# A change to a kernel

A Trainium2 kernel in Tile. Each change is traced through the code before it is run; then its result is given, and at the end why.

## The reference

~~~python
import numpy as np
def setup_inputs():
    batch, m, k, h, n = 16, 512, 768, 3072, 768
    return {
        "x": np.random.randn(batch, m, k).astype(np.float32),
        "w1": np.random.randn(k, h).astype(np.float32),
        "b1": np.random.randn(h).astype(np.float32),
        "w2": np.random.randn(h, n).astype(np.float32),
    }
def reference(x: np.ndarray, w1: np.ndarray, b1: np.ndarray,
              w2: np.ndarray) -> np.ndarray:
    y = np.matmul(x, w1) + b1
    y = np.maximum(y, 0)
    return np.matmul(y, w2).astype(np.float32)
import numpy as _np_drawn
_drawn = setup_inputs
def setup_inputs():
    _np_drawn.random.seed(7499854)
    return _drawn()
~~~

## The kernel

This version passes the check below.

~~~python
from contextlib import ExitStack
import concourse.bass as bass
import concourse.tile as tile
from concourse import bass_utils, mybir
from concourse._compat import with_exitstack
from concourse.masks import make_identity
FP32 = mybir.dt.float32
BF16 = mybir.dt.bfloat16
@with_exitstack
def kernel_body(
    ctx: ExitStack,
    tc: tile.TileContext,
    x: bass.AP,
    w1: bass.AP,
    b1: bass.AP,
    w2: bass.AP,
    out: bass.AP,
):
    nc = tc.nc
    P = 128
    xf = x.flatten_outer_dims()
    of = out.flatten_outer_dims()
    M, K = xf.shape
    K2, H = w1.shape
    H2, N = w2.shape
    assert K2 == K and H2 == H
    KS = K // P
    HS = H // P
    M_BLK = 512
    MSUB = M_BLK // P
    NBLK = M // M_BLK
    NF = 384
    NH = N // NF
    const_pool = ctx.enter_context(tc.tile_pool(name="const", bufs=1))
    w1_sb = const_pool.tile([P, KS, H], BF16)
    w2_sb = const_pool.tile([P, HS, N], BF16)
    b1_sb = const_pool.tile([P, HS], FP32)
    ident = const_pool.tile([P, P], BF16)
    make_identity(nc, ident)
    xload_pool = ctx.enter_context(tc.tile_pool(name="xload", bufs=8))
    xt_pool = ctx.enter_context(tc.tile_pool(name="xt", bufs=3))
    yt_pool = ctx.enter_context(tc.tile_pool(name="yt", bufs=2))
    osb_pool = ctx.enter_context(tc.tile_pool(name="osb", bufs=6))
    tr_psum = ctx.enter_context(tc.tile_pool(name="trps", bufs=2, space=bass.MemoryType.PSUM))
    mm1_psum = ctx.enter_context(tc.tile_pool(name="mm1ps", bufs=2, space=bass.MemoryType.PSUM))
    mm2_psum = ctx.enter_context(tc.tile_pool(name="mm2ps", bufs=4, space=bass.MemoryType.PSUM))
    w1r = w1.rearrange("(ko ki) h -> ki ko h", ki=P)
    def load_xblock(blk):
        m0 = blk * M_BLK
        xls = []
        for ms in range(MSUB):
            xl = xload_pool.tile([P, K], BF16, name="xl")
            nc.gpsimd.dma_start(
                out=xl, in_=xf[m0 + ms * P: m0 + (ms + 1) * P, :])
            xls.append(xl)
        return xls
    def transpose_xblock(xls):
        xt = xt_pool.tile([P, KS, M_BLK], BF16, name="xt")
        for ms in range(MSUB):
            trp = tr_psum.tile([P, KS, P], BF16, name="trp")
            for k in range(KS):
                nc.tensor.transpose(trp[:, k, :],
                                    xls[ms][:, k * P:(k + 1) * P], ident)
            nc.vector.tensor_copy(out=xt[:, :, ms * P:(ms + 1) * P], in_=trp)
        return xt
    def load_w1(ht0, ht1):
        for ht in range(ht0, ht1):
            nc.gpsimd.dma_start(out=w1_sb[:, :, ht * P:(ht + 1) * P],
                                in_=w1r[:, :, ht * P:(ht + 1) * P])
    def load_w2(h0, h1):
        for h in range(h0, h1):
            nc.gpsimd.dma_start(out=w2_sb[:, h, :],
                                in_=w2[h * P:(h + 1) * P, :])
    def mm1(xt):
        yt = yt_pool.tile([P, HS, M_BLK], BF16, name="yt")
        for ht in range(HS):
            ps = mm1_psum.tile([P, M_BLK], FP32, name="mm1p")
            for k in range(KS):
                nc.tensor.matmul(ps,
                                 lhsT=w1_sb[:, k, ht * P:(ht + 1) * P],
                                 rhs=xt[:, k, :],
                                 start=(k == 0), stop=(k == KS - 1))
            nc.scalar.activation(out=yt[:, ht, :], in_=ps,
                                 func=mybir.ActivationFunctionType.Relu,
                                 bias=b1_sb[:, ht:ht + 1])
        return yt
    def mm2(blk, yt):
        m0 = blk * M_BLK
        for ms in range(MSUB):
            osb = osb_pool.tile([P, N], FP32, name="osb")
            pss = [mm2_psum.tile([P, NF], FP32, tag="mm2", name="mm2p")
                   for _ in range(NH)]
            for h in range(HS):
                for j in range(NH):
                    nc.tensor.matmul(pss[j],
                                     lhsT=yt[:, h, ms * P:(ms + 1) * P],
                                     rhs=w2_sb[:, h, j * NF:(j + 1) * NF],
                                     start=(h == 0), stop=(h == HS - 1))
            for j in range(NH):
                nc.vector.tensor_copy(out=osb[:, j * NF:(j + 1) * NF],
                                      in_=pss[j])
            nc.sync.dma_start(out=of[m0 + ms * P: m0 + (ms + 1) * P, :],
                              in_=osb)
    xls0 = load_xblock(0)
    nc.sync.dma_start(out=b1_sb, in_=b1.rearrange("(t p) -> p t", p=P))
    load_w1(0, 6)
    xls1 = load_xblock(1)
    load_w1(6, HS)
    load_w2(0, HS)
    xls_next = [xls0, xls1]
    for blk in range(NBLK):
        xls = xls_next.pop(0)
        xt = transpose_xblock(xls)
        if blk + 2 < NBLK:
            xls_next.append(load_xblock(blk + 2))
        yt = mm1(xt)
        mm2(blk, yt)
_INS = ['x', 'w1', 'b1', 'w2']
_OUTS = [((16, 512, 768), 'float32')]
def kernel(**inputs):
    import numpy as _np
    import concourse.bacc as _bacc
    import concourse.tile as _tile
    from concourse import mybir as _mybir
    from concourse.bass_utils import run_bass_kernel_spmd as _run
    nc = _bacc.Bacc("TRN2", target_bir_lowering=False, num_devices=1)
    arrays, args = {}, []
    for name in _INS:
        a = _np.ascontiguousarray(inputs[name])
        if a.dtype.kind in "iu":
            a = a.astype(_np.int64)
        arrays[f"in_{name}_dram"] = a
        args.append(nc.dram_tensor(f"in_{name}_dram", a.shape, _mybir.dt.from_np(a.dtype), kind="ExternalInput").ap())
    for i, (shape, dtype) in enumerate(_OUTS):
        dt = _mybir.dt.from_np(_np.dtype(dtype))
        args.append(nc.dram_tensor(f"out_{i}_dram", shape, dt, kind="ExternalOutput").ap())
    with _tile.TileContext(nc) as tc:
        kernel_body(tc, *args)
    r = _run(nc, [arrays], core_ids=[0])
    got = tuple(r.results[0][f"out_{i}_dram"] for i in range(len(_OUTS)))
    return got[0]
~~~

## The check

Each version is built for the chip and then run in the instruction-level simulator with its race detector on. The run must end, and the outputs must be finite and agree with the reference within bounds. A version can fail by a data race, a semaphore race, a deadlock, NaN or inf, wrong values, a read of memory that it has not written, or a refusal by the build. The simulator fills memory that was never written with NaN and refuses most reads of bytes that still belong to an earlier tile. Tile gives a tile its slot at its first write; tiles of one tag take their slots in the order in which the code first writes them, while other ready work may be reordered; a deadlock over slots is found when the kernel is built. The race detector takes semaphore waits and drains, with what follows from them, as order. Queue order serves between TensorE's matmuls and transposes, except in the row-tile case below; on another engine it does not order a compute instruction's write after an earlier compute instruction's read, whatever the distance. It also counts as data races, when nothing orders them, two engines on one PSUM bank and 32-partition quadrant, reads included; two matmuls from different row tiles of one tiling mode into one bank and quadrant; and two Pool instructions in which different Q7 cores both read or both write the same 16 partitions, the cores being counted from each operand's start partition. A wait on an engine's compute instruction covers its earlier compute instructions. Most reads of SBUF or PSUM bytes last written under another tensor's name are refused, padding included.

## Change 1, to the kernel above

~~~diff
--- before.py
+++ after.py
@@ -5,7 +5,433 @@
 from concourse._compat import with_exitstack
 from concourse.masks import make_identity
 FP32 = mybir.dt.float32
+FP16 = mybir.dt.float16
 BF16 = mybir.dt.bfloat16
+I32 = mybir.dt.int32
+ALU = mybir.AluOpType
+ACTF = mybir.ActivationFunctionType
+AX = mybir.AxisListType
+PSUM = bass.MemoryType.PSUM
+P = 128
+YS = 1.0 / 16.0
+X_HI, W1_HI, W2_HI, B_HI = 10.0, 12.0, 4096.0, 60000.0
+X_LO, W1_LO, W2_LO = 0.125, 0.125, 2.0 ** -6
+def general_path(ctx, tc, xf, w1, b1, w2, of):
+    nc = tc.nc
+    M, K = xf.shape
+    H, N = w2.shape
+    KS, HS, MB = K // P, H // P, 512
+    NF = N // 2
+    const = ctx.enter_context(tc.tile_pool(name="gconst", bufs=1))
+    w1_sb = const.tile([P, KS, H], BF16, name="gw1")
+    w2_sb = const.tile([P, HS, N], BF16, name="gw2")
+    b1_sb = const.tile([P, HS], FP32, name="gb1")
+    ident = const.tile([P, P], BF16, name="gident")
+    make_identity(nc, ident)
+    nc.sync.dma_start(out=b1_sb, in_=b1.rearrange("(t p) -> p t", p=P))
+    nc.gpsimd.dma_start(out=w1_sb, in_=w1.rearrange("(t p) h -> p t h", p=P))
+    nc.gpsimd.dma_start(out=w2_sb, in_=w2.rearrange("(t p) n -> p t n", p=P))
+    xl_pool = ctx.enter_context(tc.tile_pool(name="gxl", bufs=2))
+    xt_pool = ctx.enter_context(tc.tile_pool(name="gxt", bufs=2))
+    yt_pool = ctx.enter_context(tc.tile_pool(name="gyt", bufs=2))
+    o_pool = ctx.enter_context(tc.tile_pool(name="go", bufs=4))
+    ps_t = ctx.enter_context(tc.tile_pool(name="gpt", bufs=2, space=PSUM))
+    ps_1 = ctx.enter_context(tc.tile_pool(name="gp1", bufs=2, space=PSUM))
+    ps_2 = ctx.enter_context(tc.tile_pool(name="gp2", bufs=4, space=PSUM))
+    for m0 in range(0, M, MB):
+        xt = xt_pool.tile([P, KS, MB], BF16, name="gxt")
+        for r in range(0, MB, P):
+            xl = xl_pool.tile([P, K], BF16, name="gxl")
+            nc.gpsimd.dma_start(out=xl, in_=xf[m0 + r:m0 + r + P, :])
+            pt = ps_t.tile([P, KS, P], BF16, name="gpt")
+            for k in range(KS):
+                nc.tensor.transpose(pt[:, k, :], xl[:, k * P:(k + 1) * P], ident)
+            nc.vector.tensor_copy(out=xt[:, :, r:r + P], in_=pt)
+        yt = yt_pool.tile([P, HS, MB], BF16, name="gyt")
+        for h in range(HS):
+            ps = ps_1.tile([P, MB], FP32, name="gp1")
+            for k in range(KS):
+                nc.tensor.matmul(ps, lhsT=w1_sb[:, k, h * P:(h + 1) * P],
+                                 rhs=xt[:, k, :], start=(k == 0), stop=(k == KS - 1))
+            nc.scalar.activation(out=yt[:, h, :], in_=ps, func=ACTF.Relu,
+                                 bias=b1_sb[:, h:h + 1])
+        for r in range(0, MB, P):
+            o = o_pool.tile([P, N], FP32, name="go")
+            for j in range(2):
+                ps = ps_2.tile([P, NF], FP32, name="gp2")
+                for h in range(HS):
+                    nc.tensor.matmul(ps, lhsT=yt[:, h, r:r + P],
+                                     rhs=w2_sb[:, h, j * NF:(j + 1) * NF],
+                                     start=(h == 0), stop=(h == HS - 1))
+                nc.vector.tensor_copy(out=o[:, j * NF:(j + 1) * NF], in_=ps)
+            nc.sync.dma_start(out=of[m0 + r:m0 + r + P, :], in_=o)
+class Strassen:
+    B11, B21, B12, B22, T2, T3, T4 = range(7)
+    T1 = B12
+    A11, A12, A22, A21, S1, S2, S4 = range(7)
+    S3 = A21
+    NCH, TP, MH = 2, 6, 512
+    def __init__(self, ctx, tc, xf, w1, b1, w2, of):
+        self.tc, self.nc = tc, tc.nc
+        self.xf, self.w1, self.b1, self.w2, self.of = xf, w1, b1, w2, of
+        self.M, self.K = xf.shape
+        self.H, self.N = w2.shape
+        self.NH = self.N // 2
+        self.NSB = self.M // (2 * self.MH)
+        self.NIT = self.NCH * self.NSB
+        assert self.K == 6 * P and self.H == self.NCH * 2 * self.TP * P
+        def pool(name, bufs, **kw):
+            return ctx.enter_context(tc.tile_pool(name=name, bufs=bufs, **kw))
+        self.const = pool("const", 1)
+        self.wpool = pool("w", 1)
+        self.xnat_pool = pool("xnat", 2)
+        self.xt_pool = pool("xt", 2)
+        self.xs_pool = pool("xs", 2)
+        self.y_pool = pool("y", self.TP + 2)
+        self.s_pool = pool("s", 2)
+        self.o_pool = pool("o", 2)
+        self.pa = pool("pa", 3, space=PSUM)
+        self.pb = pool("pb", 2, space=PSUM)
+        self.pc = pool("pc", 3, space=PSUM)
+        self.w1s = [None] * self.TP
+        self.w2s = [None] * self.TP
+        self.x = {}
+        self.y = {}
+        self.nstat = 0
+    def constants(self):
+        nc = self.nc
+        HS = self.H // P
+        self.ident = self.const.tile([P, P], FP16, name="ident")
+        make_identity(nc, self.ident)
+        self.b1_sb = self.const.tile([P, HS], FP32, name="b1_sb")
+        nc.sync.dma_start(out=self.b1_sb, in_=self.b1.rearrange("(t p) -> p t", p=P))
+        self.b1y = self.const.tile([P, HS], FP32, name="b1y")
+        nc.vector.tensor_scalar(out=self.b1y, in0=self.b1_sb, scalar1=YS, scalar2=None,
+                                op0=ALU.mult)
+        self.xstat = self.const.tile([P, self.M // P], FP32, name="xstat")
+        self.w1stat = self.const.tile([P, self.NCH * self.TP], FP32, name="w1stat")
+        self.w2stat = self.const.tile([P, self.NCH * self.TP], FP32, name="w2stat")
+    def load_w1(self, c, t):
+        nc = self.nc
+        w = self.wpool.tile([P, 7, 3, P], FP16, name=f"w1s{t}")
+        self.w1s[t] = w
+        w1r = self.w1.rearrange("(k p) h -> p k h", p=P)
+        for half in range(2):
+            h0 = ((2 * c + half) * self.TP + t) * P
+            nc.gpsimd.dma_start(
+                out=w[:, 2 * half:2 * half + 2].rearrange("p a k h -> p (a k) h"),
+                in_=w1r[:, :, h0:h0 + P])
+    def load_w2(self, c, t):
+        nc = self.nc
+        w = self.wpool.tile([P, 7, self.NH], FP16, name=f"w2s{t}")
+        self.w2s[t] = w
+        for half in range(2):
+            h0 = ((2 * c + half) * self.TP + t) * P
+            nc.gpsimd.dma_start(
+                out=w[:, half:half + 3:2, :],
+                in_=self.w2[h0:h0 + P, :].rearrange("p (a n) -> p a n", a=2))
+    def sums_w(self, w):
+        nc = self.nc
+        for o, i, j in ((self.T3, self.B22, self.B12), (self.T1, self.B12, self.B11),
+                        (self.T2, self.B22, self.T1), (self.T4, self.B21, self.T2)):
+            nc.vector.tensor_tensor(out=w[:, o], in0=w[:, i], in1=w[:, j],
+                                    op=ALU.subtract)
+    def stat_w(self, stat, c, t, w):
+        free = "p a k h -> p (a k h)" if len(w.shape) == 4 else "p a n -> p (a n)"
+        i = c * self.TP + t
+        self.nc.vector.tensor_reduce(out=stat[:, i:i + 1], in_=w[:, 0:4].rearrange(free),
+                                     axis=AX.X, op=ALU.max, apply_absolute_value=True)
+    def load_x(self, it):
+        nc = self.nc
+        m0 = (it % self.NSB) * 2 * self.MH
+        self.xnat = []
+        for half in range(2):
+            xn = self.xnat_pool.tile([P, 4, self.K], FP16, name="xn")
+            r = self.xf[m0 + half * self.MH:m0 + (half + 1) * self.MH, :]
+            nc.gpsimd.dma_start(out=xn, in_=r.rearrange("(s p) k -> p s k", p=P))
+            self.xnat.append(xn)
+    def alloc_x(self, it):
+        xt = self.xt_pool.tile([P, 6, 2 * self.MH], FP16, name="xt")
+        xs = self.xs_pool.tile([P, 4, 3, self.MH], FP16, name="xs")
+        self.x[it] = (xt, xs)
+    def transpose_x_dma(self, it, half):
+        xt, _ = self.x[it]
+        for s in range(4):
+            c0 = half * self.MH + s * P
+            self.nc.sync.dma_start_transpose(out=xt[:, :, c0:c0 + P],
+                                             in_=self.xnat[half][:, s, :])
+    def transpose_x_pe(self, it):
+        nc = self.nc
+        xt, _ = self.x[it]
+        for half in range(2):
+            for s in range(4):
+                pt = self.pa.tile([P, 6, P], FP16, name="a")
+                for k in range(6):
+                    nc.tensor.transpose(pt[:, k, :],
+                                        self.xnat[half][:, s, k * P:(k + 1) * P], self.ident)
+                c0 = half * self.MH + s * P
+                if s % 2:
+                    nc.scalar.copy(out=xt[:, :, c0:c0 + P], in_=pt)
+                else:
+                    nc.vector.tensor_copy(out=xt[:, :, c0:c0 + P], in_=pt)
+    def stat_x(self, it, half, s):
+        i = (it * 2 + half) * 4 + s
+        self.nc.vector.tensor_reduce(out=self.xstat[:, i:i + 1],
+                                     in_=self.xnat[half][:, s, :], axis=AX.X, op=ALU.max,
+                                     apply_absolute_value=True)
+    def sums_x(self, it, which):
+        nc = self.nc
+        xt, xs = self.x[it]
+        a11, a12 = xt[:, 0:3, 0:self.MH], xt[:, 3:6, 0:self.MH]
+        a21, a22 = xt[:, 0:3, self.MH:], xt[:, 3:6, self.MH:]
+        o, i, j, op = (
+            (xs[:, 0], a21, a22, ALU.add),
+            (xs[:, 1], xs[:, 0], a11, ALU.subtract),
+            (xs[:, 2], a11, a21, ALU.subtract),
+            (xs[:, 3], a12, xs[:, 1], ALU.subtract))[which]
+        nc.vector.tensor_tensor(out=o, in0=i, in1=j, op=op)
+    def first(self, it, t):
+        nc = self.nc
+        c = it // self.NSB
+        xt, xs = self.x[it]
+        w = self.w1s[t]
+        MH = self.MH
+        g = {}
+        h1, h2 = (2 * c * self.TP + t), ((2 * c + 1) * self.TP + t)
+        bias1, bias2 = self.b1y[:, h1:h1 + 1], self.b1y[:, h2:h2 + 1]
+        y = self.y_pool.tile([P, 7, MH], FP16, name="y")
+        self.y[it, t] = y
+        def mm(ps, rhs, slot, start):
+            for k in range(3):
+                nc.tensor.matmul(ps, lhsT=w[:, slot, k, :], rhs=rhs[:, k, :],
+                                 start=(start and k == 0), stop=(k == 2),
+                                 skip_group_check=True)
+        def p1():
+            g["a"] = self.pa.tile([P, MH], FP32, name="a")
+            mm(g["a"], xt[:, 0:3, 0:MH], self.B11, True)
+            g["s1"] = self.s_pool.tile([P, MH], FP32, name="s1")
+            nc.scalar.activation(out=g["s1"], in_=g["a"], func=ACTF.Identity,
+                                 bias=bias1, scale=YS)
+        def p2():
+            g["b"] = self.pb.tile([P, MH], FP32, name="b")
+            mm(g["b"], xt[:, 3:6, 0:MH], self.B21, True)
+            nc.vector.scalar_tensor_tensor(out=y[:, self.A11], in0=g["b"], scalar=YS,
+                                           in1=g["s1"], op0=ALU.mult, op1=ALU.add)
+        def p6():
+            mm(g["a"], xs[:, 1], self.T2, False)
+            g["s2"] = self.s_pool.tile([P, MH], FP32, name="s2")
+            nc.scalar.activation(out=g["s2"], in_=g["a"], func=ACTF.Identity,
+                                 bias=bias2, scale=YS)
+        def p5():
+            g["c"] = self.pc.tile([P, MH], FP32, name="c")
+            mm(g["c"], xs[:, 0], self.T1, True)
+            g["s5"] = self.s_pool.tile([P, MH], FP32, name="s5")
+            nc.scalar.activation(out=g["s5"], in_=g["c"], func=ACTF.Identity,
+                                 bias=bias2, scale=YS)
+        def p7():
+            mm(g["a"], xs[:, 2], self.T3, False)
+            nc.vector.scalar_tensor_tensor(out=y[:, self.A22], in0=g["a"], scalar=YS,
+                                           in1=g["s5"], op0=ALU.mult, op1=ALU.add)
+        def p3():
+            mm(g["c"], xs[:, 3], self.B22, False)
+            nc.vector.scalar_tensor_tensor(out=y[:, self.A12], in0=g["c"], scalar=YS,
+                                           in1=g["s2"], op0=ALU.mult, op1=ALU.add)
+            nc.vector.tensor_scalar(out=y[:, 0:3], in0=y[:, 0:3], scalar1=0.0,
+                                    scalar2=None, op0=ALU.max)
+        def p4():
+            mm(g["a"], xt[:, 3:6, MH:], self.T4, False)
+            nc.scalar.activation(out=y[:, self.A21], in_=g["a"], func=ACTF.Relu,
+                                 bias=bias1, scale=YS)
+            tt = nc.vector.tensor_tensor
+            tt(out=y[:, self.S1], in0=y[:, self.A21], in1=y[:, self.A22], op=ALU.add)
+            tt(out=y[:, self.S3], in0=y[:, self.A11], in1=y[:, self.A21], op=ALU.subtract)
+            tt(out=y[:, self.S2], in0=y[:, self.S1], in1=y[:, self.A11], op=ALU.subtract)
+            tt(out=y[:, self.S4], in0=y[:, self.A12], in1=y[:, self.S2], op=ALU.subtract)
+        return [p1, p2, p6, p5, p7, p3, p4]
+    def second(self, it, j):
+        nc = self.nc
+        c, sb = divmod(it, self.NSB)
+        NH = self.NH
+        ys = [self.y[it, t] for t in range(self.TP)]
+        ws = list(self.w2s)
+        g = {}
+        inv = 1.0 / YS
+        def mm(ps, op, slot, start):
+            for t in range(self.TP):
+                nc.tensor.matmul(ps, lhsT=ys[t][:, op, j * P:(j + 1) * P],
+                                 rhs=ws[t][:, slot, :], start=(start and t == 0),
+                                 stop=(t == self.TP - 1), skip_group_check=True)
+        def copy(name, ps):
+            g[name] = self.s_pool.tile([P, self.MH], FP32, name=name)
+            nc.scalar.activation(out=g[name][:, 0:NH], in_=ps, func=ACTF.Copy, scale=inv)
+        def add(o, ps, s):
+            nc.vector.scalar_tensor_tensor(out=o, in0=ps, scalar=inv, in1=g[s][:, 0:NH],
+                                           op0=ALU.mult, op1=ALU.add)
+        def store(o, half):
+            r = sb * 2 * self.MH + half * self.MH + j * P
+            if c == 0:
+                nc.sync.dma_start(out=self.of[r:r + P, :], in_=o)
+            else:
+                nc.gpsimd.dma_start(out=self.of[r:r + P, :], in_=o, accum_op=ALU.add)
+        def p1():
+            g["a"] = self.pa.tile([P, self.MH], FP32, name="a")[:, 0:NH]
+            mm(g["a"], self.A11, self.B11, True)
+            copy("s1", g["a"])
+        def p2():
+            g["b"] = self.pb.tile([P, self.MH], FP32, name="b")[:, 0:NH]
+            mm(g["b"], self.A12, self.B21, True)
+            g["o1"] = self.o_pool.tile([P, self.N], FP32, name="o1")
+            add(g["o1"][:, 0:NH], g["b"], "s1")
+        def p6():
+            mm(g["a"], self.S2, self.T2, False)
+            copy("s2", g["a"])
+        def p5():
+            g["c"] = self.pc.tile([P, self.MH], FP32, name="c")[:, 0:NH]
+            mm(g["c"], self.S1, self.T1, True)
+            copy("s5", g["c"])
+        def p7():
+            mm(g["a"], self.S3, self.T3, False)
+            g["o2"] = self.o_pool.tile([P, self.N], FP32, name="o2")
+            add(g["o2"][:, NH:], g["a"], "s5")
+        def p3():
+            mm(g["c"], self.S4, self.B22, False)
+            add(g["o1"][:, NH:], g["c"], "s2")
+            store(g["o1"], 0)
+        def p4():
+            mm(g["a"], self.A22, self.T4, False)
+            nc.scalar.activation(out=g["o2"][:, 0:NH], in_=g["a"], func=ACTF.Copy,
+                                 scale=inv)
+            store(g["o2"], 1)
+        return [p1, p2, p6, p5, p7, p3, p4]
+    def out_of_range(self):
+        nc = self.nc
+        viol = self.const.tile([P, 7], FP32, name="viol")
+        ext = self.const.tile([P, 7], FP32, name="ext")
+        col = 0
+        for stat, hi, lo in ((self.xstat, X_HI, X_LO), (self.w1stat, W1_HI, W1_LO),
+                             (self.w2stat, W2_HI, W2_LO)):
+            for op, lim, cmp in ((ALU.max, hi, ALU.is_gt), (ALU.min, lo, ALU.is_lt)):
+                e = ext[:, col:col + 1]
+                nc.vector.tensor_reduce(out=e, in_=stat, axis=AX.X, op=op)
+                nc.vector.tensor_scalar(out=viol[:, col:col + 1], in0=e, scalar1=lim,
+                                        scalar2=None, op0=cmp)
+                col += 1
+        e = ext[:, col:col + 1]
+        nc.vector.tensor_reduce(out=e, in_=self.b1_sb, axis=AX.X, op=ALU.max,
+                                apply_absolute_value=True)
+        nc.vector.tensor_scalar(out=viol[:, col:col + 1], in0=e, scalar1=B_HI,
+                                scalar2=None, op0=ALU.is_gt)
+        ones = self.const.tile([P, 1], FP16, name="ones")
+        nc.vector.memset(ones, 1.0)
+        v16 = self.const.tile([P, 7], FP16, name="v16")
+        nc.vector.tensor_copy(out=v16, in_=viol)
+        ps = self.pb.tile([P, self.MH], FP32, name="b")
+        nc.tensor.matmul(ps[0:1, 0:7], lhsT=ones, rhs=v16, start=True, stop=True)
+        tot = self.const.tile([1, 1], FP32, name="tot")
+        nc.vector.tensor_reduce(out=tot, in_=ps[0:1, 0:7], axis=AX.X, op=ALU.add)
+        flag = self.const.tile([1, 1], I32, name="flag")
+        nc.vector.tensor_copy(out=flag, in_=tot)
+        return nc.values_load(flag[0:1, 0:1], min_val=0, max_val=7 * P,
+                              skip_runtime_bounds_check_because="a count of at most 7 * 128")
+    def run(self):
+        TP, NSB, NIT = self.TP, self.NSB, self.NIT
+        self.constants()
+        self.load_w1(0, 0)
+        self.load_x(0)
+        for t in range(1, TP):
+            self.load_w1(0, t)
+        self.alloc_x(0)
+        self.transpose_x_pe(0)
+        self.sums_w(self.w1s[0])
+        for i in range(4):
+            self.sums_x(0, i)
+        for half in range(2):
+            for s in range(4):
+                self.stat_x(0, half, s)
+        self.load_x(1)
+        for t in range(TP):
+            self.load_w2(0, t)
+        groups = []
+        def m1(it, t):
+            groups.append(("m1", it, t))
+        for t in range(TP):
+            m1(0, t)
+        for it in range(NIT):
+            if it + 1 < NIT:
+                m1(it + 1, 0)
+                m1(it + 1, 1)
+            for j in range(4):
+                groups.append(("m2", it, j))
+            if it + 1 < NIT:
+                for t in range(2, TP):
+                    m1(it + 1, t)
+        order = sorted((7 * n + 2 * i, n, i) for n in range(len(groups)) for i in range(7))
+        steps = {}
+        self.bad = None
+        for _, n, i in order:
+            kind, it, q = groups[n]
+            if i == 0:
+                self.before(kind, it, q)
+                steps[n] = (self.first if kind == "m1" else self.second)(it, q)
+            steps[n][i]()
+            self.after(kind, it, q, i)
+            if i == 6:
+                del steps[n]
+    def before(self, kind, it, q):
+        if kind == "m1" and it == 0 and q >= 1:
+            self.sums_w(self.w1s[q])
+        if kind == "m1" and it == self.NSB and q in (0, 1):
+            pass
+    def after(self, kind, it, q, i):
+        TP, NSB, NIT = self.TP, self.NSB, self.NIT
+        if kind == "m1" and it >= 1 and q == 0 and i == 0 and it + 1 < NIT:
+            self.load_x(it + 1)
+        if kind == "m2" and it + 2 < NIT:
+            if q == 0 and i == 1:
+                self.alloc_x(it + 2)
+                self.transpose_x_dma(it + 2, 0)
+            if q == 0 and i == 4:
+                self.transpose_x_dma(it + 2, 1)
+            if q in (1, 2) and it + 2 < NSB and i in (0, 2, 3, 5):
+                self.stat_x(it + 2, q - 1, (0, 2, 3, 5).index(i))
+            if q == 2 and i in (1, 4):
+                self.sums_x(it + 2, i // 4)
+            if q == 3 and i in (1, 4):
+                self.sums_x(it + 2, 2 + i // 4)
+        if kind == "m1" and it == 0:
+            if q == 1 and i == 0:
+                self.alloc_x(1)
+                self.transpose_x_dma(1, 0)
+                self.transpose_x_dma(1, 1)
+            if q == 3 and i in (1, 2, 4, 6):
+                self.stat_x(1, 0, (1, 2, 4, 6).index(i))
+            if q == 4 and i in (1, 2, 4, 6):
+                self.stat_x(1, 1, (1, 2, 4, 6).index(i))
+            if q == 5 and i in (0, 2, 4, 6):
+                self.sums_x(1, i // 2)
+        if kind == "m1" and it == 1 and q in (0, 1) and i in (1, 3, 5):
+            self.sums_w(self.w2s[3 * q + i // 2])
+        if kind == "m2" and it in (1, NSB + 1) and i in (1, 4):
+            k = q * 2 + i // 4
+            if k < TP:
+                self.stat_w(self.w1stat, it // NSB, k, self.w1s[k])
+        if kind == "m2" and it in (2, NSB + 2) and i in (1, 4):
+            k = q * 2 + i // 4
+            if k < TP:
+                self.stat_w(self.w2stat, it // NSB, k, self.w2s[k])
+        if kind == "m1" and it == NSB - 1 and i == 6:
+            self.load_w1(1, q)
+        if kind == "m2" and it == NSB - 2 and q == 3 and i in (2, 5):
+            self.sums_w(self.w1s[i // 3])
+        if kind == "m2" and it == NSB - 1 and i == 3:
+            self.sums_w(self.w1s[2 + q])
+        if kind == "m2" and it == NSB - 1 and q == 3 and i == 6:
+            for t in range(TP):
+                self.load_w2(1, t)
+        if kind == "m1" and it == NSB + 1 and q in (0, 1) and i in (1, 3, 5):
+            self.sums_w(self.w2s[3 * q + i // 2])
+        if kind == "m2" and it == NSB + 3 and q == 3 and i == 6:
+            self.bad = self.out_of_range()
 @with_exitstack
 def kernel_body(
     ctx: ExitStack,
@@ -16,105 +442,15 @@
     w2: bass.AP,
     out: bass.AP,
 ):
-    nc = tc.nc
-    P = 128
     xf = x.flatten_outer_dims()
     of = out.flatten_outer_dims()
-    M, K = xf.shape
-    K2, H = w1.shape
-    H2, N = w2.shape
-    assert K2 == K and H2 == H
-    KS = K // P
-    HS = H // P
-    M_BLK = 512
-    MSUB = M_BLK // P
-    NBLK = M // M_BLK
-    NF = 384
-    NH = N // NF
-    const_pool = ctx.enter_context(tc.tile_pool(name="const", bufs=1))
-    w1_sb = const_pool.tile([P, KS, H], BF16)
-    w2_sb = const_pool.tile([P, HS, N], BF16)
-    b1_sb = const_pool.tile([P, HS], FP32)
-    ident = const_pool.tile([P, P], BF16)
-    make_identity(nc, ident)
-    xload_pool = ctx.enter_context(tc.tile_pool(name="xload", bufs=8))
-    xt_pool = ctx.enter_context(tc.tile_pool(name="xt", bufs=3))
-    yt_pool = ctx.enter_context(tc.tile_pool(name="yt", bufs=2))
-    osb_pool = ctx.enter_context(tc.tile_pool(name="osb", bufs=6))
-    tr_psum = ctx.enter_context(tc.tile_pool(name="trps", bufs=2, space=bass.MemoryType.PSUM))
-    mm1_psum = ctx.enter_context(tc.tile_pool(name="mm1ps", bufs=2, space=bass.MemoryType.PSUM))
-    mm2_psum = ctx.enter_context(tc.tile_pool(name="mm2ps", bufs=4, space=bass.MemoryType.PSUM))
-    w1r = w1.rearrange("(ko ki) h -> ki ko h", ki=P)
-    def load_xblock(blk):
-        m0 = blk * M_BLK
-        xls = []
-        for ms in range(MSUB):
-            xl = xload_pool.tile([P, K], BF16, name="xl")
-            nc.gpsimd.dma_start(
-                out=xl, in_=xf[m0 + ms * P: m0 + (ms + 1) * P, :])
-            xls.append(xl)
-        return xls
-    def transpose_xblock(xls):
-        xt = xt_pool.tile([P, KS, M_BLK], BF16, name="xt")
-        for ms in range(MSUB):
-            trp = tr_psum.tile([P, KS, P], BF16, name="trp")
-            for k in range(KS):
-                nc.tensor.transpose(trp[:, k, :],
-                                    xls[ms][:, k * P:(k + 1) * P], ident)
-            nc.vector.tensor_copy(out=xt[:, :, ms * P:(ms + 1) * P], in_=trp)
-        return xt
-    def load_w1(ht0, ht1):
-        for ht in range(ht0, ht1):
-            nc.gpsimd.dma_start(out=w1_sb[:, :, ht * P:(ht + 1) * P],
-                                in_=w1r[:, :, ht * P:(ht + 1) * P])
-    def load_w2(h0, h1):
-        for h in range(h0, h1):
-            nc.gpsimd.dma_start(out=w2_sb[:, h, :],
-                                in_=w2[h * P:(h + 1) * P, :])
-    def mm1(xt):
-        yt = yt_pool.tile([P, HS, M_BLK], BF16, name="yt")
-        for ht in range(HS):
-            ps = mm1_psum.tile([P, M_BLK], FP32, name="mm1p")
-            for k in range(KS):
-                nc.tensor.matmul(ps,
-                                 lhsT=w1_sb[:, k, ht * P:(ht + 1) * P],
-                                 rhs=xt[:, k, :],
-                                 start=(k == 0), stop=(k == KS - 1))
-            nc.scalar.activation(out=yt[:, ht, :], in_=ps,
-                                 func=mybir.ActivationFunctionType.Relu,
-                                 bias=b1_sb[:, ht:ht + 1])
-        return yt
-    def mm2(blk, yt):
-        m0 = blk * M_BLK
-        for ms in range(MSUB):
-            osb = osb_pool.tile([P, N], FP32, name="osb")
-            pss = [mm2_psum.tile([P, NF], FP32, tag="mm2", name="mm2p")
-                   for _ in range(NH)]
-            for h in range(HS):
-                for j in range(NH):
-                    nc.tensor.matmul(pss[j],
-                                     lhsT=yt[:, h, ms * P:(ms + 1) * P],
-                                     rhs=w2_sb[:, h, j * NF:(j + 1) * NF],
-                                     start=(h == 0), stop=(h == HS - 1))
-            for j in range(NH):
-                nc.vector.tensor_copy(out=osb[:, j * NF:(j + 1) * NF],
-                                      in_=pss[j])
-            nc.sync.dma_start(out=of[m0 + ms * P: m0 + (ms + 1) * P, :],
-                              in_=osb)
-    xls0 = load_xblock(0)
-    nc.sync.dma_start(out=b1_sb, in_=b1.rearrange("(t p) -> p t", p=P))
-    load_w1(0, 6)
-    xls1 = load_xblock(1)
-    load_w1(6, HS)
-    load_w2(0, HS)
-    xls_next = [xls0, xls1]
-    for blk in range(NBLK):
-        xls = xls_next.pop(0)
-        xt = transpose_xblock(xls)
-        if blk + 2 < NBLK:
-            xls_next.append(load_xblock(blk + 2))
-        yt = mm1(xt)
-        mm2(blk, yt)
+    with ExitStack() as main:
+        s = Strassen(main, tc, xf, w1, b1, w2, of)
+        with tc.manual_schedule():
+            s.run()
+    with tc.If(s.bad > 0, preferred_fallthrough_block=False):
+        with ExitStack() as general:
+            general_path(general, tc, xf, w1, b1, w2, of)
 _INS = ['x', 'w1', 'b1', 'w2']
 _OUTS = [((16, 512, 768), 'float32')]
 def kernel(**inputs):
~~~

### Trace

1. The diff, hunk by hunk.
 - Header: FP16, I32 and enum names, `YS`, and the range limits.
 - `general_path`: the old algorithm with its own pools (PSUM 2+2+4 banks).
 - `Strassen`: FP16 weights in seven slots per tile, pools `w`, `xnat`, `xt`, `xs`, `y`, `s`, `o`, and PSUM `pa` 3, `pb` 2, `pc` 3.
 - `run/before/after`: a hand-interleaved order of 7-step groups.
 - `kernel_body`: `tc.manual_schedule()` around `run`, then `tc.If(s.bad > 0)` around the general path.

2. SBUF bytes per partition.
 - w: 12 × 5376 = 64512. xnat: 2 × 6144 = 12288. xt: 24576. xs: 24576.
 - y: 8 × 7168 = 57344. s: 3 tags × 2 × 2048 = 12288. o: 2 × 2 × 3072 = 12288.
 - Sum 207872, plus about 1024 of constants = 208896. The limit is near 212992, so about 4 KiB remains.
 - PSUM is 3+2+3 = 8 banks; the FP16 transpose tile of 1536 B shares tag "a" and fits one bank. The general pools (about 150 KiB) open after `main` closes.

3. Is the algebra right? `sums_w` gives T3=B22-B12, T1=B12-B11 in place, T2=B22-T1, T4=B21-T2. `sums_x` gives S1=A21+A22, S2=S1-A11, S3=A11-A21, S4=A12-S2.
 - Bank a holds M1, then +S2T2, then +S3T3, then +A22T4. Bank c holds S1T1, then +S4B22.
 - A11=M1+M2; A12=(M1+M6)+(M5+M3); A22=(M1+M6+M7)+M5; A21=M1+M6+M7+M4. These are the Winograd forms.
 - Biases: columns of half 0 take `bias1` and half 1 `bias2`, both scaled by YS. `second` multiplies by 16. Right.

4. Layouts. `load_w1` fills slots 0,1 from column half 0 (k 0-2, then 3-5: B11, B21) and slots 2,3 from half 1 (B12, B22). `load_w2` uses `half:half+3:2`: rows of half 0 go to 0 and 2, half 1 to 1 and 3. Both match the class constants. S3 overwrites A21 only after S1 has read it, and `second` never uses A21 itself.

5. Accumulation with `start=False` after a mid-group read: each open group has its own bank, and only the first matmul of a bank's tile has start. The Trainium skill's PSUM page allows a synchronised read of a partial sum. Relu on `y[:, 0:3]` comes at p3, after A22 at p7.

6. Interleave. Step i of group n is at 7n+2i, so group n ends at 7n+12 and n+2 starts at 7n+14; at most two groups overlap.
 - a: two live, three slots. c lives from i=3 to 5. s2 lives 7n+4 to 7n+10, the next at 7n+11. o1 spans i=1..5 and o2 i=4..6, two slots each. All fit.

7. y has 8 slots. By m2(0,0) they hold y(0,0..5), y(1,0), y(1,1). Group n = m2(0,3) last reads y(0,*) at 7n+12; m1(1,2) is group n+1 and its p2 first writes y(1,2) at 7n+9. Does this lock?
 - VectorE waits for the TensorE matmuls of n.6. TensorE before that runs n+1.1 (a fresh b), n.5 (c, read by the ScalarE s5 copy), n+1.2 (a, read by the ScalarE s1) and n.6 (a, whose last reader is the VectorE add of n.4, before the blocked write).
 - None needs VectorE work behind the block. With engines in their own order the wait resolves. If `manual_schedule` demanded one total order for slots as well, the build would find a deadlock. Its body is not printed, so this stays a risk.

8. x buffers. `load_x(it+1)` at m1(it,0).0 reuses xnat(it), whose transposes and stats ran in m2(it-2,0..2), or for it=1 in m1(0,1),(0,3),(0,4). xt(it+2) is first written at m2(it,0).1, after m1(it,5).6 is the last reader of xt(it). xs(1,3) is made at m1(0,5).6 (7n+12) and used at m1(1,0).5 (7n+17). The last trip: m1(14,0) loads x for 15. No gap.

9. Weight reuse. NSB=8.
 - `load_w1(1,q)` follows m1(7,q).6, the last reader. `sums_w` for 0,1 is at m2(6,3), for 2..5 at m2(7,q).3, all before m1(8,·) uses them.
 - w2 sums: w2s[5] at m1(1,1).5, time 7n+10; m2(0,0).2 reads T2 at 7n+11, and earlier steps read only slots 0 and 1. Chunk 1 loads come after m2(7,3).6 and are summed in m1(9,0),(9,1).

10. DRAM accumulation. Chunk 0 stores by sync; chunk 1 adds with `accum_op` on gpsimd to the same rows eight blocks later. The Trainium skill's DMA page says an accumulate must wait for the earlier DMA's semaphore. Even if only tiles are tracked, the two-slot o1/o2 reuse makes the next writer wait for the store's completion, and the accumulate follows later writers of those tags. It is ordered. Cast and accumulate are on Pool, as that page demands.

11. DMA transposes are 2-byte, into SBUF, all from `nc.sync`, with 128 partitions and 256-byte offsets. One stream only, so the corruption named in that page is avoided. out[p,k,m] equals in[m,128k+p], the same layout as the PE form.

12. Range flag. xstat's 64 columns: it 0, 1 and 2..7, eight each. w1stat and w2stat: 12 each, at it 1/9 and 2/10, all before m2(11,3).6. For w, slot 2 holds B12-B11, max near 7 < 12; x max near 5.5 < 10; row maxima are far above the low limits. The count is 0, so the branch is skipped. `ones`, `v16`, `tot` and `flag` are each written before being read.

13. Numbers: hidden values are near 28, /16 gives about 2, safe in FP16; FP16 keeps three more mantissa bits than BF16, which outweighs the Strassen growth. Narrow PSUM writes occur only in transposes, in even unit-step runs.

14. Weighing: no certain fault was found. The riskiest new access is the first write of y(it+1,2) through `self.y_pool.tile([P, 7, MH]...)`, with `pool("y", self.TP + 2)`; it closes because TensorE reaches `mm(g["a"], self.A22, self.T4, False)` without needing later VectorE work. The remaining doubt is a build-time slot deadlock there. The forecast is a pass.

Verdict before the run: it passes the check (chance of passing: 75 in 100).

### Result

The version read memory that it had not written, or went out of bounds.

~~~text
RuntimeError: Attempt to read data for sbuf tensor y_8058 (id: 786) accessed memory that's potentially conflicting with
  - y_7502 (line 202, id: 734)
~~~

## Trying a fix

The message refuses a read of y_8058 (id 786) where the bytes still belong to y_7502 (id 734, line 202). For `it` = 15, `run` adds no m1 groups, so m2(15,0) directly follows m1(15,5). If that group is n, `7 * n + 2 * i` puts m2's p2, reading `A12`, at 7n+9; m1 writes `A12` at 7n+10. Its p6 reads `S2` at 7n+11, before the write at 7n+12, and p1 takes `A11` before its `ALU.max`. The 52 ids fit eight m1 groups with four SBUF tiles and four m2 groups with five, so likely y(14,3) and y(15,5). Earlier m2 blocks have two m1 groups between. The order line needs a gap; moving m1 groups earlier would exceed eight y slots.

~~~diff
--- before.py
+++ after.py
@@ -366,5 +366,6 @@
                 for t in range(2, TP):
                     m1(it + 1, t)
-        order = sorted((7 * n + 2 * i, n, i) for n in range(len(groups)) for i in range(7))
+        order = sorted((7 * (n + (n >= len(groups) - 4)) + 2 * i, n, i)
+                       for n in range(len(groups)) for i in range(7))
         steps = {}
         self.bad = None
~~~

The last four groups are m2(15,0) to m2(15,3). Shifted by 7, the first starts at 7n+14, after m1(15,5) has written its last operand at 7n+12, so p1, p2 and p6 read finished slots. No tile or byte is added, and fewer groups overlap at the seam. The earlier order is untouched. The failing read comes near the end, but a race or a value fault reported only later may still be hidden. Chance of passing: 85 in 100.

The patched version passed the check.

The run confirms the early reads in `m2(15,0)` as the fault, and no other one showed; the patched version was not run on a chip. The patch cures the fault: `m2(15,0)` now starts at 7n+14, after `p4`'s last write. It gives up only the interleaving of `m1(15,5)` with `m2(15,0)`. The pair of tiles behind the ids stays an inference from counting.

## Why change 1 failed

The rule comes from the check: most reads of bytes last written under another tensor's name are refused. A read has to come after its write in the order in which the code issues the two. Before the change, `yt = mm1(xt)` was finished in program order before `mm2(blk, yt)` began.

By the code's order, a chip would compute `m2(15,0)` with stale and un-rectified slots of y(15,5) (not run); `m2(15,1)` starts at 7n+14 and is not affected.

The trace in hindsight. Step 6 turned `order = sorted((7 * n + 2 * i, n, i) ...)` into lifetimes of banks and scratch tiles only. It never compared the time y is written with the time the next group reads it. Step 5 noted that Relu comes at p3 but did not ask who reads before it. Step 8 took the last trip for x alone and closed with "No gap".

The guard `if it + 1 < NIT` in `run` was the place to look: it shows which groups are absent at it=15.

Step 7's deadlock doubt, carried into step 14, did not come about: the failing version reached a simulated read, and the patched version built too. Step 14's forecast of a pass was wrong, and the access at fault was the early read of y(15,5), not the first write that it named as riskiest.

To carry over. When groups of steps are interleaved by a time formula, compare the time of each producer's last write with the first read by every group that uses the result, slot by slot. Repeat this for the last iteration, where guards drop the groups that normally stand between them.
